# A change to a kernel

A Trainium2 kernel in raw Bass. Each change is traced through the code before it is run; then its result is given, and at the end why.

## The inputs

From the reference program:

~~~python
D_MODEL = 2048
BATCH = 1
SEQ = 128
DEPTH = 2
DEC_BATCH = 1
DEC_SEQ = 128
PAST_LEN = 128
GRID_W = 64
N_MIXERS = 2
N_HEADS = 16
HEAD_DIM = D_MODEL // N_HEADS
NA_ROWS_MAX = 8
NA_COLS = 16
RPB_R = 2 * NA_ROWS_MAX - 1
RPB_C = 2 * NA_COLS - 1
S5_CH = 16
S5_GROUPS = D_MODEL // S5_CH
S5_P = 64
Q_BLOCK = 128
EPS = 1e-6
DT_MIN = 0.001
DT_MAX = 0.1
kernel_name = "hybrid_na_s5_prefix_denoise_step"
_drawn_inputs = setup_inputs
def setup_inputs(seed: int = 0) -> dict:
    key = jax.random.key(seed)
    ks = jax.random.split(key, 32)
    f32 = jnp.float32
    d = D_MODEL
    sd = d ** -0.5
    def nrm(k, shape, s=1.0):
        return jax.random.normal(k, shape, f32) * s
    n_idx = jnp.arange(S5_P, dtype=f32)
    return {
        "x_prompt": nrm(ks[0], (BATCH, SEQ, d)),
        "x_sample": nrm(ks[1], (DEC_BATCH, DEC_SEQ, d)),
        "cache_l0_k": nrm(ks[2], (DEC_BATCH, PAST_LEN, N_HEADS, HEAD_DIM)),
        "cache_l0_v": nrm(ks[3], (DEC_BATCH, PAST_LEN, N_HEADS, HEAD_DIM)),
        "state_l1_s5": nrm(ks[4], (DEC_BATCH, 2, 2, S5_GROUPS, S5_P), 0.5),
        "c": nrm(ks[5], (DEC_BATCH, d)),
        "c_ctx": nrm(ks[6], (d,)),
        "l0_norm_g": 1.0 + nrm(ks[7], (d,), 0.1),
        "l0_w_ada": nrm(ks[8], (d, 3 * d), 0.5 * sd),
        "l0_b_ada": nrm(ks[9], (3 * d,), 0.01),
        "l0_w_in": nrm(ks[10], (d, 4 * d), sd),
        "l0_rpb": nrm(ks[11], (N_HEADS, RPB_R, RPB_C), 0.1),
        "l0_w_out": nrm(ks[12], (d, d), sd),
        "l1_norm_g": 1.0 + nrm(ks[13], (d,), 0.1),
        "l1_w_ada": nrm(ks[14], (d, 3 * d), 0.5 * sd),
        "l1_b_ada": nrm(ks[15], (3 * d,), 0.01),
        "l1_w_in": nrm(ks[16], (d, 2 * d), sd),
        "l1_a_re": -0.5 + nrm(ks[17], (2, S5_GROUPS, S5_P), 0.01),
        "l1_a_im": jnp.pi * n_idx + nrm(ks[18], (2, S5_GROUPS, S5_P), 0.01),
        "l1_log_dt": jax.random.uniform(ks[19], (2, S5_GROUPS), f32,
                                        minval=math.log(DT_MIN), maxval=math.log(DT_MAX)),
        "l1_b_re": nrm(ks[20], (2, S5_GROUPS, S5_P, S5_CH), (2.0 * S5_CH) ** -0.5),
        "l1_b_im": nrm(ks[21], (2, S5_GROUPS, S5_P, S5_CH), (2.0 * S5_CH) ** -0.5),
        "l1_c_re": nrm(ks[22], (2, S5_GROUPS, S5_CH, S5_P), (2.0 * S5_P) ** -0.5),
        "l1_c_im": nrm(ks[23], (2, S5_GROUPS, S5_CH, S5_P), (2.0 * S5_P) ** -0.5),
        "l1_d": nrm(ks[24], (d,)),
        "l1_w_glu": nrm(ks[25], (d, d), sd),
        "l1_b_glu": nrm(ks[26], (d,), 0.01),
        "l1_w_out": nrm(ks[27], (d, d), sd),
        "final_norm_g": 1.0 + nrm(ks[28], (d,), 0.1),
    }
def setup_inputs(seed=0):
    import zlib
    import numpy as np
    out = dict(_drawn_inputs(seed))
    spreads = {}
    factors = {'cache_l0_k': 2.937,
     'l0_b_ada': 4.257,
     'l0_rpb': 64.0,
     'l1_b_ada': 3.047,
     'l1_a_re': 20.615,
     'l1_b_glu': 64.0,
     'l1_c_re': 3.219,
     'l1_c_im': 3.234}
    for name, (base, spread) in spreads.items():
        noise = np.random.default_rng([zlib.crc32(name.encode()), seed]).standard_normal(out[name].shape)
        drawn = base * np.exp(spread * noise) if base else spread * noise
        out[name] = __import__('jax').numpy.asarray(drawn.astype(out[name].dtype))
    for name, factor in factors.items():
        out[name] = (out[name] * factor).astype(out[name].dtype)
    return out
~~~

## The kernel

This version passes the check below. Parts that the changes do not touch are left out, as marked.

~~~python
import math
from contextlib import ExitStack
import concourse.bass as bass
from concourse import mybir
import numpy as np
F32 = mybir.dt.float32
F32R = mybir.dt.float32r
ALU = mybir.AluOpType
ACT = mybir.ActivationFunctionType
AX = mybir.AxisListType.X
P = 128
D = 2048
KT = D // P
NS = 2
BN = 512
CK = 4
NCK = KT // CK
# ... lines 18 to 21 left out
GRID_W, NA_COLS, NA_ROWS = 64, 16, 8
NEG = -1e30
S5G, S5P, S5C = 128, 64, 16
CH = 4
NCH = P // CH
# ... lines 27 to 33 left out
B_IN0, B_OUT0, B_IN1, B_GLU, B_OUT1, B_END = 0, 16, 20, 28, 32, 36
EARLY = 8
E_SLOTS = 6
N_EARLY = EARLY * NCK
# ... lines 38 to 41 left out
TG = KT // 2
STAGES = (B_IN0, B_OUT0, B_IN1, B_GLU, B_OUT1)
# ... lines 44 to 59 left out
FIN_B = (7, 11, 15, B_IN1)
B_TURNS = B_GLU
ORDER_AT = tuple(UB * (B_IN1 + 1 + w) + 4 for w in range(NW))
# ... lines 63 to 86 left out
Y_AT = tuple(x + (4, 4, 3, 4)[w] for w, x in enumerate(HY_AT))
X_AT = ((), tuple(UB * B_OUT0 + u for u in (-4, -2, -1, 1, 1, 2, 3, 4)),
        tuple(UB * B_IN1 + u for u in (0, 0, 0, 1, 2, 3, 4, 5)),
# ... lines 90 to 108 left out
def pairs_at(g):
    return tuple(p for p in range(N_EARLY // 2) if (g == 0 or 2 * g - 3.2 <= pair_unit(p) - 0.25) and pair_unit(p) - 0.25 < 2 * g - 1.2)
# ... lines 111 to 114 left out
def s5_at(starts, n, k):
    return next(((w, k - x) for w, x in enumerate(starts) if 0 <= k - x < n), None)
def quarters_at(starts, k):
    return [(w, q) for w, x in enumerate(starts) for q in range(4) if x + (q // 2 if w == NW - 1 else q) == k]
def outputs_at(k):
    return [(w, k - x) for w, x in enumerate(Y_AT) if 0 <= k - x < 4]
def ahead(k):
    return [(i, g) for i, units in enumerate(X_AT) for g, x in enumerate(units) if x == k]
# ... lines 123 to 127 left out
ATT_HB = (11, 19, 23, 24, 25, 26, 29, 30, 30, 31)
def attention_at(k, what):
    i = ATTENTION.index(what)
    return next((hb for hb in range(4) if k == (32 * hb + ATT_HB[i] if hb else ATT_0[i])), None)
def splits_at(k):
    last = UB * (B_END - 1)
    if k < 29:
        return {21: (22,), 22: (23, 24), 23: (25,), 24: (26, 27), 25: (28,), 26: (29, 30), 27: (31,), 28: (32,)}.get(k, ())
    if k < last - 2:
        return (k + 4,)
    return {last - 2: (last + 2, last + 3), last - 1: (last + 4, last + 5), last: (last + 6, last + 7)}.get(k, ())
def acc_bank(b):
# ... lines 140 to 145 stand in the diff
    return sum(x <= b for x in FIN_B)
def ada_order(b):
    return sum(ada_beside(x) for x in range(b))
def build(nc, d):
    with ExitStack() as ctx:
        K = 1024
        def at(name, shape, off, dt=F32):
            return nc.alloc_sbuf_tensor_at(name, shape, dt, offset=16512 + off)
        def sem(name):
            return ctx.enter_context(nc.semaphore(name))
        raw = at("raw", [P, 4, CK * BN], 0)
# ... lines 157 to 162 stand in the diff
        X = at("X", [P, NS, D], 112 * K)
        gate = at("gate", [P, NS, D], 128 * K)
        WA = at("WA", [P, NS, D], 144 * K)
        m = 160 * K
        const = at("const", [P, 2 * P + 2 * KT], m)
        ident = const[:, 0:P]
        bT = const[:, P:P + 96].rearrange("p (a i) -> p a i", i=4)
        gT = const[:, P + 96:2 * P].rearrange("p (l k) -> p l k", k=KT)
        condT = const[:, 2 * P:].rearrange("p (k s) -> p k s", s=NS)
        coef = at("coef", [P, NW, 2, 2, 2 * GW], m + 2 * K)
        shT = at("shT", [P, 2, KT, NS], m + 6 * K + 768)
        gsT = at("gsT", [P, 2, KT, NS], m + 7 * K + 256)
        stat = at("stat", [P, 32], m + 7 * K + 640)
        modt = at("modt", [P, 64], m + 7 * K + 768)
        cT32 = at("cT32", [P, KT, 32], m + 8 * K)
# ... lines 178 to 181 left out
        early = [at(f"early{i}", [P, CK * BN], x) for i, x in enumerate((112 * K, 120 * K, ar, ar + 8 * K))]
# ... lines 183 to 207 left out
        ctab = [at(f"ctab{i}", [P, 2, CH, GQ, S5C], x) for i, x in enumerate((64 * K, 68 * K, ar, ar + 4 * K))]
# ... lines 209 to 213 left out
        hy = [at(f"hy{i}", [P, 2, 8, NCH, NS], x) for i, x in enumerate((ar + 16 * K, ar + 20 * K, ar + 24 * K, m + 8 * K))]
# ... lines 215 to 220 left out
        Y = at("Y", [P, NS, D], 48 * K)
        bglu = at("bglu", [P, D], ar)
        gfin = at("gfin", [P, D], ar + 8 * K)
        tg = at("tg", [P, 4, BN], ar + 16 * K)
        ps = ctx.enter_context(nc.psum_tensor("ps", [P, 8, BN], F32))
        band_d = nc.dram_tensor("band_scratch", (NW, 4, 4, 2, S5C, NDL * S5C), F32).ap()
        bt_d = nc.dram_tensor("btab_scratch", (NW, P, NR * 2 * P), F32).ap()
        ct_d = nc.dram_tensor("ctab_scratch", (NW, P, 4, 2 * CH * GQ * S5C), F32).ap()
        u_d = nc.dram_tensor("u_scratch", (NS * P, D), F32).ap()
        x_keep = nc.dram_tensor("x_keep", (P, NS * D), F32).ap()
        gate_d = nc.dram_tensor("gate_rows", (2, NS * D), F32).ap()
        y_d = nc.dram_tensor("y_scratch", (NS * P, D), F32).ap()
        s_const, s_pole, s_x = sem("const_in"), sem("poles_in"), sem("x_in")
# ... lines 234 to 246 stand in the diff
        s_ang, s_exp, s_pow = sem("s5_angles"), sem("s5_exp"), sem("s5_powers")
        s_pwb, s_pwc = sem("b_powers"), sem("c_powers")
        s_btm, s_btT, s_bs = sem("b_table"), sem("b_tr"), sem("b_staged")
        s_bsout = [sem(f"b_stored{i}") for i in range(2)]
        s_ctm, s_ends, s_bbm = sem("c_table"), sem("c_ends"), sem("bb_ready")
        s_ctout, s_dm, s_f = sem("c_stored"), sem("skip_in"), sem("s5_factors")
        s_band, s_bandsb, s_bandd, s_bandout = sem("band_pe"), sem("band_sb"), sem("band_d"), sem("band_stored")
        s_attin, s_kvout = sem("att_in"), sem("kv_out")
        s_qT, s_qTsb, s_kT, s_kTsb = sem("qT_pe"), sem("qT_sb"), sem("kT_pe"), sem("kT_sb")
        s_sc, s_sub, s_prob = sem("scores"), sem("scores_shifted"), sem("probs")
        s_pT, s_pTsb, s_pv, s_og = sem("pT_pe"), sem("pT_sb"), sem("pv"), sem("gated_o")
# ... lines 258 to 276 left out
        def entering(w, q):
            xs = slice(16 * q, 16 * q + 16)
            first = h0[:, w, :, xs].rearrange("p i (x s) -> p i x s", s=NS)
            src = sb[:, w % 2, 0:NCH - 1, :, xs].rearrange("p k i (x s) -> p i x k s", s=NS)
            return hy[q], first, src
        def wait_evacuated(eng, b):
            if b < B_OUT0:
                eng.wait_ge(s_evA, NS * (b + 1))
            elif b < B_IN1:
                eng.wait_ge(s_evV, NS * (b - B_OUT0 + 1))
            elif b < B_GLU:
                eng.wait_ge(s_evA, NS * (B_OUT0 + b - B_IN1 + 1))
            else:
                eng.wait_ge(s_evV, NS * (B_IN1 - B_OUT0 + b - B_GLU + 1))
# ... lines 291 to 296 stand in the diff
        def chain(eng, s):
            n = [0]
            def mark(ins):
                n[0] += 1
                ins.then_inc(s, 1)
                eng.wait_ge(s, n[0])
            return mark
        @block.sync
        def _(sp):
            for st in range(NS):
                sp.dma_start(WA[:, st], d["x"][st]).then_inc(s_x, 16)
            def b_table_quarter(n):
                if n == 0:
                    for half in range(2):
                        sp.wait_ge(s_bsout[half], 16 * NQ)
                    sp.wait_ge(s_ctout, 16 * NQ)
                    sp.wait_ge(s_bandout, 128 * NW)
                if n >= 4:
                    sp.wait_ge(s_S, n - 3)
                sp.dma_start(btab[:, n % 4].rearrange("p r i c -> p (r i c)"),
                             bt_d[n // 4, :, n % 4 * 4 * 2 * P:(n % 4 + 1) * 4 * 2 * P]).then_inc(s_bt[n % 4], 16)
            def store_u(w):
                for st in range(NS):
                    sp.wait_ge(s_evA, NS * (B_OUT0 + w) + st + 1)
                    sp.dma_start(u_d[st * P:(st + 1) * P, w * BN:(w + 1) * BN], ub[w % 2][:, st]).then_inc(s_ubout[w % 2], 16)
            def load_u(w):
                sp.wait_ge(s_ubout[w % 2], 32 * (w // 2 + 1))
                if w == 0:
                    sp.wait_ge(s_adaout, GATE1 + 1)
                else:
                    sp.wait_ge(s_u2p, 2 * w)
                for gh in range(2):
                    for st in range(NS):
                        src = u_d[st * P:(st + 1) * P, w * BN:(w + 1) * BN]
                        sp.dma_start(u2[gh * M2 + st:(gh + 1) * M2:NS],
                                     src.rearrange("(k t) (e g c) -> k t e g c", t=CH, e=2, g=2)[:, :, :, gh]).then_inc(s_u2, 16)
            for g in range(B_END * NCK):
# ... lines 334 to 336 left out
                for e in [2 * p + i for p in pairs_at(g) for i in range(2)]:
                    if e >= E_SLOTS:
                        sp.wait_ge(s_ada0, e - E_SLOTS + 1)
                    dst, landed = early_slot(e)
                    sp.dma_start(dst, d["wada"][e // NCK, :, e % NCK]).then_inc(landed, 16)
                if g >= 4:
                    sp.wait_ge(s_wused, 2 * (g - 3))
                slot = w_slot(g)[0]
                sp.dma_start(raw[:, slot], d["w"][g]).then_inc(s_raw[slot], 16)
                for w in range(NW):
                    if g == NCK * (B_IN1 + w + 1) + 3:
                        store_u(w)
                    if g == NCK * (B_IN1 + w + 1) + 4:
                        load_u(w)
                b, half = (g // NCK - 1, 1) if g % NCK == 1 else (g // NCK, 0)
# ... lines 352 to 362 stand in the diff
            sp.dma_start(d["y"][1, :, 0:2 * BN], X[:, 1, 0:2 * BN]).then_inc(s_out, 16)
            sp.wait_ge(s_out, 48)
        @block.gpsimd
        def _(pool):
            seq = chain(pool, s_pool)
            for name, dst in (("ldt", tmp[:, 0]), ("are", tmp[:, 1]), ("aim", tmp[:, 2])):
                pool.dma_start(dst, d[name]).then_inc(s_pole, 16)
            pool.dma_start(dm[:], d["dm"][0]).then_inc(s_dm, 16)
            seq(nc.gpsimd.memset(bbf[:], 0.0))
            seq(nc.gpsimd.memset(bbb[:], 0.0))
            fwd, bwd = slice(0, S5P), slice(S5P, P)
            def b_inputs(n):
# ... lines 375 to 385 left out
                pool.wait_ge(s_pwc, n + 1)
            def quarter(n):
                w = n // 4
                if n >= 1 and n % 4 == 0:
                    store_bands(w - 1)
                    pool.dma_start(dm[:], d["dm"][w]).then_inc(s_dm, 16)
                pool.wait_ge(s_bbm, n + 1)
                if n >= 1:
                    pool.wait_ge(s_band, n)
                    pool.wait_ge(s_ctout, 16 * n)
                seq(nc.gpsimd.tensor_copy(bbf[fwd], bb[fwd]))
                seq(nc.gpsimd.tensor_copy(bbb[bwd], bb[bwd]))
# ... lines 398 to 403 stand in the diff
                    last = nc.gpsimd.tensor_scalar(ce[:, 1, j], par[:, 3], -1.0, None, ALU.mult)
                    if j == 0:
                        seq(last)
                last.then_inc(s_ends, 1)
                pool.wait_ge(s_ends, n + 1)
                pool.wait_ge(s_ctm, 2 * (n + 1))
                pool.dma_start(ct_d[w, :, n % 4].rearrange("p (i x) -> p i x", i=2),
                               ce[:, :, 1:CH + 1].rearrange("p i t g c -> p i (t g c)")).then_inc(s_ctout, 16)
                if n + 1 < NQ:
                    c_inputs(n + 1)
            def store_bands(w):
                pool.wait_ge(s_bandd, 4 * (w + 1))
# ... lines 416 to 427 left out
                pool.wait_ge(s_growout, 32 * (lay + 1))
            def gate_load(lay):
                pool.dma_start(gate[:].rearrange("p s c -> p (s c)"), gate_d[lay].partition_broadcast(P)).then_inc(s_gatein, 16)
            def attention_inputs(hb):
                for name, dst in (("bias", bias_b), ("kcT", kc_b), ("vc", vc_b)):
                    pool.dma_start(dst[:], d[name][hb]).then_inc(s_attin, 16)
            gate_bias(0)
            b_inputs(0)
            c_inputs(0)
            for hb in range(NH // HB):
                if hb >= 1:
# ... lines 439 to 455 stand in the diff
            pool.wait_ge(s_kvout, 16 * 8)
            for st in range(NS):
                pool.dma_start(X[:, st], d["x"][st]).then_inc(s_x2in, 16)
            quarter(12)
            for i in range(1, 4):
                quarter(12 + i)
            store_bands(NW - 1)
            for half in range(2):
                pool.wait_ge(s_bsout[half], 16 * NQ)
            for w in range(NW):
                for src, dst, ri, sign in ((0, 0, 0, 1.0), (0, 1, 1, 1.0), (1, 0, 1, -1.0), (1, 1, 0, 1.0)):
                    o = coef[:, w, dst, src].rearrange("p (x s) -> p x s", s=NS)
                    power = apw[:, ri, CH, w * GW:(w + 1) * GW].unsqueeze(2).to_broadcast([P, GW, NS])
                    last = nc.gpsimd.tensor_scalar(o, power, sign, None, ALU.mult)
                    if (w, src, dst) != (NW - 1, 1, 1):
# ... lines 471 to 496 left out
            def entering_backward(w):
# ... lines 498 to 500 left out
                for q in range(4):
# ... lines 502 to 506 left out
                    pool.wait_ge(s_wused, HY_AT[w] + q + 1)
                    dst, first, src = entering(w, q)
                    nc.gpsimd.tensor_copy(dst[S5P:P, :, :, NCH - 1], first[S5P:P])
                    nc.gpsimd.tensor_copy(dst[S5P:P, :, :, 0:NCH - 1], src[S5P:P, :, :, ::-1]).then_inc(s_hyb, 1)
# ... lines 511 to 540 left out
            gate_load(1)
# ... lines 542 to 549 left out
        def _(pe):
            mm = nc.tensor.matmul
            tr = nc.tensor.transpose
            def ada_tile(kt, rhs):
                for j in range(4):
                    last = mm(ps[32 * j:32 * j + 32, 4], cT32[:, kt], rhs[:, j * BN:(j + 1) * BN],
                              start=kt == 0, stop=kt == KT - 1)
                return last
            pe.wait_ge(s_cond, 1)
            def ada_early(p):
                for e in (2 * p, 2 * p + 1):
# ... lines 561 to 564 left out
                    src, landed = early_slot(e)
                    pe.wait_ge(landed, 16 * (e // E_SLOTS + 1))
                    for i in range(CK):
                        kt = e % NCK * CK + i
                        for j in range(4):
                            c0 = i * BN + j * P
                            last = mm(ps[32 * j:32 * j + 32, 4, 0:P], cT32[:, kt], src[:, c0:c0 + P],
                                      start=kt == 0, stop=kt == KT - 1)
                    last.then_inc(s_ada0, 1)
# ... lines 574 to 578 left out
            def tables(k):
                for n in range(NQ):
                    units = table_units(n)
                    for half in range(2):
                        if k == transposed_at(n)[half]:
                            if half == 0:
# ... lines 585 to 589 left out
                                if n >= 3:
                                    pe.wait_ge(s_og, 2 * min(n // 3, 4))
# ... lines 592 to 601 left out
                            for r in range(2):
                                for ri in range(2):
                                    c0 = (2 * r + ri) * P
                                    src = bt[:, ri, 4 * half + 2 * r:4 * half + 2 * r + 2].rearrange("p e c -> p (e c)")
                                    last = tr(ps[:, table_bank(n, half), c0:c0 + P], src, ident[:])
# ... lines 607 to 625 left out
            def transposed(i, g):
                n = TG * i + g
                src = (WA, WA, WA, Y, WA)[i]
                if i == 0:
                    pe.wait_ge(s_xn, g // 2 + 1)
                if i == 1:
                    pe.wait_ge(s_og, 2 * (g // 2 + 1) if g < 4 else 8)
# ... lines 633 to 652 left out
                for k in range(2):
                    for st in range(NS):
                        last = tr(ps[:, x_bank(n), (2 * k + st) * P:(2 * k + st + 1) * P],
                                  src[:, st, (2 * g + k) * P:(2 * g + k + 1) * P], ident[:])
                last.then_inc(s_tp, 1)
            def unit(k0, b, u):
# ... lines 659 to 662 left out
                elif u == 0 and b >= T_IN0:
                    wait_evacuated(pe, b - 3 if b in (T_IN0, T_IN0 + 1, B_TURNS + 3, B_TURNS + 4) else b - 2)
                pe.wait_ge(s_lo, k0 + 1)
                if u == UB - 1 and (B_OUT0 <= b < B_IN1 or b >= B_OUT1):
# ... lines 667 to 670 left out
                last.then_inc(s_wused, 1)
            def products(k0, b, u, streams):
                hi, slot = whi_at(k0), w_slot(k0 // 2)[0]
                for k in range(2):
                    kt = 2 * u + k
                    for st in streams:
                        acc = ps[:, acc_bank(b) + st]
                        mm(acc, xhi[:, kt, st], hi[:, k], start=kt == 0, stop=False)
                        mm(acc, xhi[:, kt, st], wlo[:, slot, k0 % 2, k], start=False, stop=False)
                        last = mm(acc, xlo[:, kt, st], hi[:, k], start=False, stop=kt == KT - 1)
# ... lines 681 to 689 left out
            def q_or_k(src, dst_bank, s):
                for st in range(NS):
                    for h in range(HB):
                        last = tr(ps[:, dst_bank + st, h * P:(h + 1) * P], src[:, st, h * P:(h + 1) * P], ident[:])
                last.then_inc(s, 1)
            def attention(k, b):
                hb = attention_at(k, "q")
                if hb is not None:
# ... lines 698 to 700 left out
                    if hb >= 1:
                        pe.wait_ge(s_og, 2 * hb)
# ... lines 703 to 745 left out
                    for h in range(HB):
                        c = slice(h * P, (h + 1) * P)
                        mm(ps[:, 5, c], pT[:, 0, c], qkvz[:, 2, 0, c], start=True, stop=True)
                        mm(ps[:, 6, c], pT[:, 1, c], qkvz[:, 2, 1, c], start=True, stop=False)
                        last = mm(ps[:, 6, c], pT[:, 2, c], vc_b[:, c], start=False, stop=True)
                    last.then_inc(s_pv, 1)
            def modulation(b, u):
                if b in (FIN_B[SHIFT1], FIN_B[SCALE1]) and u == 3:
                    pe.wait_ge(s_adasb, EARLY + fins(b) - 1)
                    pe.wait_ge(s_sub, 3 * (b // 4 + 1))
                    for i in range(4):
# ... lines 757 to 763 stand in the diff
                        if n == KT * SHIFT1:
# ... lines 765 to 772 stand in the diff
                    pe.wait_ge(s_adaout, fins(B_END))
                else:
                    pe.wait_ge(s_uTsb, 2 * w)
                for i in range(2):
                    for v in range(4):
                        last = tr(ps[:, 5 + i, v * P:(v + 1) * P], u2p[:, 4 * i + v], ident[:])
                    last.then_inc(s_uT, 1)
            def s5_sums(w, q):
                n = 4 * w + q
                if q == 0:
                    pe.wait_ge(s_uTsb, 2 * (w + 1))
                pe.wait_ge(s_bt[q], 16 * (w + 1))
                if n >= 1:
                    pe.wait_ge(s_Ssb, 4 * n)
                for ri in range(2):
                    for k in range(4):
                        for e in range(2):
                            h = slice(e * M2, (e + 1) * M2)
                            c0 = (4 * ri + k) * M2
                            last = mm(ps[:, (4, 7)[e], c0:c0 + M2], btab[h, q, k, ri],
# ... lines 793 to 835 left out
            for k in range(NU - UB):
                b, u = place(k)
                if u == 0 and b == B_IN1:
# ... lines 839 to 842 left out
                for p in range(2, N_EARLY // 2):
# ... lines 844 to 855 left out
        def _(act):
            af = nc.scalar.activation
# ... lines 858 to 860 left out
            af(cT32[:, :, 0:NS], condT[:], ACT.Silu).then_inc(s_cond, 1)
            def square_sums(src, c, junk, before, added=None):
                for st in range(NS):
# ... lines 864 to 867 left out
                    af(junk(st), src[:, st, c * BN:(c + 1) * BN], ACT.Square,
# ... lines 869 to 871 left out
            def junk_wa(st):
                return WA[:, st, 0:BN]
            def root(i):
                act.wait_ge(s_rstd, 2 * i + 1)
                af(stat[:, 8 * i + 4:8 * i + 6], stat[:, 8 * i + 2:8 * i + 4], ACT.Sqrt).then_inc(s_stat, 1)
                act.wait_ge(s_rstd, 2 * i + 2)
            def scale_rows(i, src, dst, blocks):
                for c in blocks:
                    cols = slice(c * BN, (c + 1) * BN)
                    for st in range(NS):
                        last = af(dst[:, st, cols], src[:, st, cols], ACT.Copy, scale=stat[:, 8 * i + 6 + st:8 * i + 7 + st])
                    last.then_inc(s_xn, 1)
            def poles():
                act.wait_ge(s_pole, 16 * 3)
                af(tmp[:, 3], tmp[:, 0], ACT.Exp).then_inc(s_exp, 1)
            def pole_angles():
                act.wait_ge(s_ang, 1)
                af(tmp[:, 5], tmp[:, 4], ACT.Exp)
                af(tmp[:, 9], tmp[:, 8], ACT.Sin)
                af(tmp[:, 10], tmp[:, 8], ACT.Sin, scale=0.5).then_inc(s_mag, 1)
            def adasb_early(c):
                act.wait_ge(s_ada0, NCK * (c + 1))
                if c >= 2:
                    act.wait_ge(s_adaE, c - 1)
                af(adasb[:, c % 2, 0:P], ps[:, 4, 0:P], ACT.Copy).then_inc(s_adasb, 1)
            def tables(k):
                for n in range(NQ):
                    units = table_units(n)
                    for half in range(2):
                        if k == transposed_at(n)[half]:
# ... lines 902 to 904 left out
                            af(bs[:, half].rearrange("p x c -> p (x c)"), ps[:, table_bank(n, half)], ACT.Copy).then_inc(s_bs, 1)
                            c0 = (n % 4 * 2 + half) * BN
                            act.wait_ge(s_bs, 2 * n + half + 1)
                            act.dma_start(bt_d[n // 4, :, c0:c0 + BN], bs[:, half].rearrange("p x c -> p (x c)")).then_inc(s_bsout[half], 16)
                    if k == units[3]:
# ... lines 910 to 913 left out
                        af(bands[:, n % 4, :, CH - 1:NDL], bank[:, 0:P].rearrange("p (e k c) -> p e k c", e=2, c=S5C), ACT.Copy)
                        af(bands[:, n % 4, :, 0:CH - 1], bank[:, P:2 * P].rearrange("p (e k c) -> p e k c", e=2, c=S5C)[
                            :, :, 0:CH - 1], ACT.Copy).then_inc(s_bandsb, 1)
            act.wait_ge(s_x, 32)
            for c in range(NCK):
                square_sums(WA, c, junk_bank, NS * c)
            act.wait_ge(s_stat, 8)
            root(0)
            scale_rows(0, WA, WA, (0,))
            poles()
            def split(k):
                g = k // 2
                slot, loads = w_slot(g)
                act.wait_ge(s_raw[slot], 16 * loads)
                last = NU - UB
                if 4 <= k < last:
                    act.wait_ge(s_wused, k - 3)
                if k >= last + 4:
                    act.wait_ge(s_wused, k - 7)
                src = raw[:, slot, (k % 2) * 2 * BN:(k % 2 + 1) * 2 * BN]
                af(whi_at(k).rearrange("p k c -> p (k c)"), src, ACT.Copy).then_inc(s_hi, 1)
            def high(i, g):
# ... lines 936 to 940 left out
                elif i in (0, 2):
# ... lines 942 to 945 left out
                    for k in range(2):
                        for st in range(NS):
                            kt = 2 * g + k
                            x = ps[:, x_bank(n), (2 * k + st) * P:(2 * k + st + 1) * P]
                            last = af(x, x, ACT.Identity, bias=shT[:, i // 2, kt, st:st + 1],
# ... lines 951 to 953 left out
                af(xhi[:, 2 * g:2 * g + 2].rearrange("p k s c -> p (k s c)"), ps[:, x_bank(n)], ACT.Copy).then_inc(s_xhi, 1)
            def evacuate_in0(b):
                hb, j = b // 4, b % 4
                if hb >= 1:
                    if j == 0:
                        act.wait_ge(s_qT, hb)
                    elif j == 1:
                        act.wait_ge(s_kT, hb)
                        act.wait_ge(s_kvout, 32 * hb)
                    elif j == 2:
                        act.wait_ge(s_pv, hb)
                        act.wait_ge(s_kvout, 32 * hb)
                    else:
                        act.wait_ge(s_og, 2 * hb)
                for st in range(NS):
                    af(qkvz[:, j, st], ps[:, acc_bank(b) + st], ACT.Silu if j == 3 else ACT.Copy).then_inc(s_evA, 1)
            def attention(k):
                hb = attention_at(k, "q")
                if hb is not None:
# ... lines 973 to 976 left out
                    for st in range(NS):
                        af(qT[:, st], ps[:, (5 if hb else 4) + st], ACT.Copy, scale=QSCALE).then_inc(s_qTsb, 1)
                hb = attention_at(k, "k")
                if hb is not None:
                    act.wait_ge(s_kT, hb + 1)
                    for st in range(NS):
                        af(kT[:, st], ps[:, 5 + st], ACT.Copy).then_inc(s_kTsb, 1)
                hb = attention_at(k, "exp")
                if hb is not None:
                    for i in range(3):
                        act.wait_ge(s_sub, 3 * hb + i + 1)
                        af(pr[:, i], pr[:, i], ACT.Exp).then_inc(s_prob, 1)
                hb = attention_at(k, "pT")
                if hb is not None:
# ... lines 991 to 993 left out
                    for i in range(3):
                        af(pT[:, i], ps[:, 5 + i], ACT.Copy).then_inc(s_pTsb, 1)
            def s5_ordered(w):
# ... lines 997 to 1001 left out
                for e in range(2):
                    dst = u2p[:].rearrange("p v (e t c) -> p v e t c", e=2, t=CH)[:, :, e]
                    af(dst, u2[:, :, e].rearrange("p t (v c) -> p v t c", c=S5C), ACT.Copy).then_inc(s_u2p, 1)
            def s5_transposed(w, i):
                act.wait_ge(s_uT, 2 * w + i + 1)
                dst = utf[:, w].rearrange("p (g v) m -> p v g m", g=2)[:, 4 * i:4 * i + 4]
                af(dst, ps[:, 5 + i].rearrange("p (v g m) -> p v g m", v=4, g=2), ACT.Copy).then_inc(s_uTsb, 1)
            def s5_sums(w, q):
# ... lines 1010 to 1019 left out
                for e in range(2):
                    bank = ps[:, (4, 7)[e]].rearrange("p (i r k s) -> p i r k s", i=2, r=4, s=NS)
                    dst = sb[:, w % 2, :, :, 16 * q:16 * q + 16].rearrange("p k i (r e s) -> p i r e k s", e=2, s=NS)[:, :, :, e]
                    nc.scalar.copy(dst[0:S5P], bank[0:S5P]).then_inc(s_Ssb, 1)
                    nc.scalar.copy(dst[S5P:P], bank[S5P:P, :, :, ::-1]).then_inc(s_Ssb, 1)
            def s5_entering(w, q):
# ... lines 1026 to 1032 left out
                dst, first, src = entering(w, q)
                fwd, bwd = dst[0:S5P], dst[S5P:P]
                af(fwd[:, :, :, 0], first[0:S5P], ACT.Copy)
                if w == NW - 1:
                    af(bwd[:, :, :, NCH - 1], first[S5P:P], ACT.Copy)
                    nc.scalar.copy(bwd[:, :, :, 0:NCH - 1], src[S5P:P, :, :, ::-1])
                nc.scalar.copy(fwd[:, :, :, 1:NCH], src[0:S5P]).then_inc(s_hy, 1)
            def s5_outputs(w, q):
# ... lines 1041 to 1045 left out
                dst = ys[:, :, 64 * q:64 * q + 64].rearrange("p t (r c) -> p t r c", r=4)
                af(dst, bank.rearrange("p (r t c) -> p t r c", r=4, t=CH), ACT.Gelu_apprx_tanh).then_inc(s_ysb, 1)
                if q == 3:
                    act.wait_ge(s_ysb, n + 1)
                    for e in range(2):
                        c0 = w * BN + e * 256
                        for st in range(NS):
                            act.dma_start(y_d[st * P:(st + 1) * P, c0:c0 + 256].rearrange("(k t) c -> k t c", t=CH),
                                          ys[e * M2 + st:(e + 1) * M2:NS]).then_inc(s_yout, 16)
            def s5_beside(k):
# ... lines 1056 to 1066 left out
                if k == Y_AT[NW - 1] + 4:
                    act.wait_ge(s_fsT, 1)
                    act.wait_ge(s_y, 4 * NW)
                    af(fso[:].rearrange("p i c -> p (i c)"), ps[:, 6, 0:2 * P], ACT.Copy).then_inc(s_fso, 1)
            adasb_early(0)
            split(0)
            high(0, 0)
            pole_angles()
            scale_rows(0, WA, WA, (1,))
            for k in range(NU):
# ... lines 1077 to 1080 left out
                if k >= T_IN0 * (EARLY - 1) and k != UB * B_IN1 - 1:
                    for x in splits_at(k):
                        split(x)
                if u == 0 and b in (FIN_B[SHIFT1], FIN_B[SCALE1]):
                    act.wait_ge(s_ada1, KT * fins(b))
                    if b == FIN_B[SCALE1]:
                        act.wait_ge(s_adafin, 1)
                    af(adasb[:, 0], ps[:, 4], ACT.Copy).then_inc(s_adasb, 1)
                if k < T_IN0 * (EARLY - 1) and k % T_IN0 == 0:
                    split(k + 1)
                if eighth_at(k):
                    adasb_early(eighth_at(k))
                    split(k + 1)
                    high(0, eighth_at(k))
                    split(k + 2)
                if k in (5, 11):
                    scale_rows(0, WA, WA, (k // 6 + 2,))
# ... lines 1098 to 1100 left out
                if u == UB - 1:
                    if b < B_GLU and not B_OUT0 <= b < B_IN1:
                        act.wait_ge(s_wused, k + 1)
                    if b < B_OUT0:
                        evacuate_in0(b)
                    if B_IN1 <= b < B_IN1 + NW:
                        w = b - B_IN1
                        if w >= 2:
                            act.wait_ge(s_ubout[w % 2], 32 * (w // 2))
                        for st in range(NS):
                            af(ub[w % 2][:, st], ps[:, acc_bank(b) + st], ACT.Copy).then_inc(s_evA, 1)
                    if b == B_IN1 + NW:
                        for i in range(2):
                            act.wait_ge(s_ubout[i], 32 * NW // 2)
# ... lines 1115 to 1121 stand in the diff
                            af(unused[:], ident[:, 0:1], ACT.Sqrt)
                        square_sums(X, b % 4, junk_wa, 9 * (1 + n // 4) + NS * (n % 4), n)
                    if b == B_IN1 - 1:
                        act.wait_ge(s_stat, 17)
                        root(1)
                        scale_rows(1, X, WA, (1, 3))
                    if B_GLU <= b < B_OUT1:
                        for st in range(NS):
                            n = NS * (b - B_GLU) + st
                            act.wait_ge(s_evV, NS * (B_IN1 - B_OUT0) + n + 1)
                            if n >= 2:
                                act.wait_ge(s_g, n - 1)
                            af(tg[:, 2 + st], tg[:, st], ACT.Sigmoid).then_inc(s_gsig, 1)
                    if k + 1 == UB * B_IN1:
                        for g in range(AHEAD):
                            high(STAGES.index(B_IN1), g)
                        split(k + 4)
            af(unused[:], ident[:, 0:1], ACT.Sqrt)
            c = NCK - 1
            for st in range(NS):
                act.wait_ge(s_x2, NS * 7 + st + 1)
                act.wait_ge(s_stat, 24 + 2 * st)
                af(junk_wa(st), X[:, st, c * BN:(c + 1) * BN], ACT.Square,
                   accum_out=stat[:, 24 + NS * c + st:25 + NS * c + st]).then_inc(s_stat, 1)
                act.wait_ge(s_rstd, 5 + 2 * st)
                af(stat[:, 20 + st:21 + st], stat[:, 18 + st:19 + st], ACT.Sqrt).then_inc(s_stat, 1)
            act.wait_ge(s_rstd, 8)
            act.wait_ge(s_xg, NCK + 1)
            af(X[:, 1, c * BN:(c + 1) * BN], Y[:, 1, c * BN:(c + 1) * BN], ACT.Copy, scale=stat[:, 23:24]).then_inc(s_finA, 1)
# ... lines 1151 to 1154 left out
        def _(dve):
# ... lines 1156 to 1227 left out
            def b_table(n, ri):
                def times(dst, power, v):
                    return tt(dst.rearrange("p (g t c) -> p g t c", t=CH, c=S5C),
# ... lines 1231 to 1237 left out
            def c_table(n, ri):
# ... lines 1239 to 1244 left out
                def times(dst, power, v):
                    return tt(dst.rearrange("p (t g c) -> p t g c", t=CH, c=S5C),
# ... lines 1247 to 1287 left out
            def split(k):
                g = k // 2
                slot = w_slot(g)[0]
                dve.wait_ge(s_hi, k + 1)
                src = raw[:, slot, (k % 2) * 2 * BN:(k % 2 + 1) * 2 * BN]
                tt(wlo[:, slot, k % 2].rearrange("p k c -> p (k c)"), src,
                   whi_at(k).rearrange("p k c -> p (k c)").bitcast(F32), ALU.subtract).then_inc(s_lo, 1)
# ... lines 1295 to 1313 left out
            def attention(k):
# ... lines 1315 to 1337 left out
                if hb is not None:
                    dve.wait_ge(s_pv, hb + 1)
                    if hb >= 1:
                        dve.wait_ge(s_og, 2 * hb)
# ... lines 1342 to 1345 left out
                if hb is not None:
                    for st in range(NS):
                        dve.wait_ge(s_evA, NS * (4 * hb + 3) + st + 1)
                        tt(WA[:, st, hb * BN:(hb + 1) * BN], tmo[:, st], qkvz[:, 3, st], ALU.mult).then_inc(s_og, 1)
            def modulation(b, u):
                if u == 1 and b in (FIN_B[GATE0], FIN_B[GATE1]):
                    lay = (FIN_B[GATE0], FIN_B[GATE1]).index(b)
                    dve.wait_ge(s_ada1, KT * fins(b))
                    dve.wait_ge(s_bg, 16 * (lay + 1))
                    tt(bgate[:], ps[:, 4], bgate[:], ALU.add).then_inc(s_adaout, 1)
                if u == 4 and b in (FIN_B[SHIFT1], FIN_B[SCALE1]):
# ... lines 1357 to 1363 left out
                    else:
                        t = modt[:, 0:KT * NS]
                        seq(tt(t.rearrange("p (j i s) -> p j i s", i=4, s=NS), val, bias, ALU.add))
                        gain = gT[:, 1].unsqueeze(2).to_broadcast([P, KT, NS])
                        nc.vector.scalar_tensor_tensor(gsT[:, 1], t.rearrange("p (k s) -> p k s", s=NS), 1.0, gain,
                                                       ALU.add, ALU.mult).then_inc(s_adaout, 1)
            def residual(b, lay, buf):
                c0 = b % 4 * BN
                dve.wait_ge(s_gatein, 16 * (lay + 1))
                for st in range(NS):
                    if st == 0:
                        dve.wait_ge(s_first, 4 * lay + b % 4 + 1)
                    else:
                        dve.wait_ge(s_wused, UB * (b + 1))
                    tt(buf[:, st], ps[:, acc_bank(b) + st], gate[:, st, c0:c0 + BN], ALU.mult).then_inc(s_evV, 1)
                    dve.wait_ge(s_evV, NS * (b - B_OUT0 if b < B_IN1 else 8 + b - B_OUT1) + st + 1)
                    tt(X[:, st, c0:c0 + BN], X[:, st, c0:c0 + BN], buf[:, st], ALU.add).then_inc(s_x2, 1)
# ... lines 1381 to 1428 left out
            split(0)
            low(0, 0)
            for k in range(NU):
                s5_beside(k + 1)
                b, u = place(k)
                for i, g in ahead(k):
                    if i == 2 and g < AHEAD:
                        continue
                    if i == 2 and g % 2 == 0:
                        modulated(i, g)
                    low(i, g)
                if k >= T_IN0 * (EARLY - 1) and k != UB * B_IN1 - 1:
                    for x in splits_at(k):
                        split(x)
                modulation(b, u)
                if k in YZ_AT:
# ... lines 1445 to 1450 stand in the diff
                    dve.wait_ge(s_yz, w + 1)
                if k < T_IN0 * (EARLY - 1) and k % T_IN0 == 0:
                    split(k + 1)
# ... lines 1454 to 1462 stand in the diff
                    first_power()
                    power(1, 1)
                if k == 2:
                    power(2, 1)
                    power(2, 2)
                    factors()
                attention(k)
                tables(k)
                if u == UB - 1:
                    if B_OUT0 <= b < B_IN1:
                        if b == B_OUT0:
                            dve.wait_ge(s_x2in, 32)
                        residual(b, 0, pr)
                    if b == B_IN1 - 1:
                        mean_squares(1)
                        dve.wait_ge(s_rstd, 4)
                        for c in (0, 2):
                            cols = slice(c * BN, (c + 1) * BN)
                            for st in range(NS):
                                last = ts(WA[:, st, cols], X[:, st, cols], stat[:, 14 + st:15 + st], None, ALU.mult)
                            last.then_inc(s_xnv, 1)
                    if B_GLU <= b < B_OUT1:
                        c0 = (b - B_GLU) * BN
                        dve.wait_ge(s_wused, k + 1)
                        dve.wait_ge(s_vec, 32)
                        for st in range(NS):
                            n = NS * (b - B_GLU) + st
                            if n >= 2:
                                dve.wait_ge(s_gsig, n - 1)
                            tt(tg[:, st], ps[:, acc_bank(b) + st], bglu[:, c0:c0 + BN], ALU.add).then_inc(s_evV, 1)
                        for st in range(NS):
                            n = NS * (b - B_GLU) + st
                            dve.wait_ge(s_gsig, n + 1)
                            g_ = WA[:, st, c0:c0 + BN]
# ... lines 1497 to 1505 left out
                    if k + 1 == UB * B_IN1:
                        i = STAGES.index(B_IN1)
# ... lines 1508 to 1511 left out
                        split(k + 4)
            cols = slice((NCK - 1) * BN, NCK * BN)
            for st in range(NS):
                dve.wait_ge(s_last, st + 1)
                tt(tg[:, st], ps[:, acc_bank(B_END - 1) + st], gate[:, st, cols], ALU.mult).then_inc(s_evV, 1)
# ... lines 1517 to 1540 left out
def _lay_out(i):
# ... lines 1542 to 1544 left out
    order = [place(k) for k in range(NU)]
    w = w[[b for b, u in order], [u for b, u in order]].reshape(NU // 2, 2, P, 2 * BN).transpose(0, 2, 1, 3)
    early = i["l0_w_ada"][:, :2 * D].reshape(NCK, CK, P, 2, EARLY, 2 * P).transpose(4, 2, 0, 1, 3, 5)
    const = [np.eye(P, dtype=f), np.stack([i["l0_b_ada"], i["l1_b_ada"]]).reshape(96, P).T,
             np.stack([i["l0_norm_g"], i["l1_norm_g"]]).reshape(2 * KT, P).T,
             np.stack([i["c_ctx"], i["c"][0]]).reshape(NS, KT, P).transpose(2, 1, 0).reshape(P, KT * NS)]
    out = {
        "x": np.stack([i["x_prompt"][0], i["x_sample"][0]]),
        "w": w.reshape(NU // 2, P, CK * BN),
        "wada": early.reshape(EARLY, P, NCK, CK * BN),
        "const": np.concatenate(const, axis=1),
        "wadag": np.stack([a.reshape(KT, P, D).transpose(1, 0, 2) for a in (
            i["l0_w_ada"][:, 2 * D:], *np.split(i["l1_w_ada"], 3, axis=1))]),
# ... lines 1558 to 1573 left out
    c0 = np.clip(q % GRID_W - NA_COLS // 2, 0, GRID_W - NA_COLS)
    ok = (k % GRID_W >= c0) & (k % GRID_W < c0 + NA_COLS)
# ... lines 1576 to 1583 left out
    st = i["state_l1_s5"][0].reshape(2, 2, NW, 2, NR, S5P)
# ... lines 1585 to 1602 left out
~~~

## The check

Each version is built for the chip and then run in the instruction-level simulator with its race detector on. The run must end, and the outputs must be finite and agree with the reference within bounds. A version can fail by a data race, a semaphore race, a deadlock, NaN or inf, wrong values, a read of memory that it has not written, or a refusal by the build. The simulator fills memory that was never written with NaN and refuses most reads of bytes that still belong to an earlier tile.

## Change 1, to the kernel above

~~~diff
--- before.py
+++ after.py
@@ -140,6 +140,7 @@
     if b < T_IN0:
         return (0, 2, 6)[b]
     return 4 if b == B_TURNS + 2 else 2 * ((b + 1 + (b > B_TURNS + 2)) % 2)
+N_LATER = 4 * KT
 def x_bank(n):
     return X_BANK[n // TG][n % TG]
 def fins(b):
@@ -157,6 +158,7 @@
         whi = at("whi", [P, 4, 2, BN], 32 * K, F32R)
         wlo = at("wlo", [P, 4, 2, 2, BN], 0, F32R)
         araw = at("araw", [P, 2, CK * BN], 64 * K)
+        araw_l = [at(f"araw_l{i}", [P, CK * BN], x) for i, x in enumerate((176 * K, 188 * K))]
         whi_l = at("whi_l", [P, 4, 2, BN], 64 * K, F32R)
         xhi = at("xhi", [P, KT, NS, P], 80 * K, F32R)
         xlo = at("xlo", [P, KT, NS, P], 96 * K, F32R)
@@ -234,13 +236,14 @@
         s_early = [sem(f"early_in{i}") for i in range(4)]
         s_parb, s_parc = sem("b_params_in"), sem("c_params_in")
         s_raw = [sem(f"raw_in{i}") for i in range(4)]
-        s_araw = [sem(f"araw_in{i}") for i in range(2)]
+        s_araw = [sem(f"araw_in{i}") for i in range(4)]
         s_hi, s_lo, s_wused = sem("w_hi"), sem("w_lo"), sem("w_used")
         s_ada0, s_ada1 = sem("ada_early_used"), sem("ada_used")
         s_cz, s_cond, s_adasb = sem("cond_zero"), sem("cond_ready"), sem("ada_sb")
         s_adaE, s_adaEout = sem("ada_early_fin"), sem("ada_early_out")
         s_adafin, s_adaout, s_bg = sem("ada_fin"), sem("ada_out"), sem("bgate_in")
         s_growout, s_gatein = sem("gate_rows_stored"), sem("gate_in")
+        s_silu = sem("z_silu")
         s_evA, s_evV = sem("acc_evacuated_act"), sem("acc_evacuated_dve")
         s_tp, s_taff, s_xhi, s_xlo = sem("t_pe"), sem("t_affine"), sem("x_hi"), sem("x_lo")
         s_dve, s_pool = sem("dve_order"), sem("pool_order")
@@ -291,6 +294,10 @@
         def whi_at(k):
             first = UB * (B_END - 1)
             return whi_l[:, k - first] if first <= k < first + 4 else whi[:, k % 4]
+        def later_slot(n):
+            if n >= N_LATER - 2:
+                return araw_l[n % 2][:], s_araw[2 + n % 2], 1
+            return araw[:, n % 2], s_araw[n % 2], (N_EARLY + E_SLOTS - 1) // E_SLOTS + n // 2 + 1
         def early_slot(e):
             i = e % E_SLOTS
             return (araw[:, i], s_araw[i]) if i < 2 else (early[i - 2][:], s_early[i - 2])
@@ -352,11 +359,14 @@
                 if g % 2 == 1 and ada_beside(b):
                     for c in (2 * half, 2 * half + 1):
                         n = NCK * ada_order(b) + c
-                        if n >= 2:
+                        dst, landed, _ = later_slot(n)
+                        if n >= N_LATER - 2:
+                            sp.wait_ge(s_og, 8)
+                        elif n >= 2:
                             sp.wait_ge(s_ada1, n - 1)
                         else:
                             sp.wait_ge(s_ada0, N_EARLY - 1 + n)
-                        sp.dma_start(araw[:, n % 2], d["wadag"][n // KT, :, n % KT]).then_inc(s_araw[n % 2], 16)
+                        sp.dma_start(dst, d["wadag"][n // KT, :, n % KT]).then_inc(landed, 16)
             sp.wait_ge(s_fin, 1)
             sp.dma_start(d["y"][0], X[:, 0]).then_inc(s_out, 16)
             sp.wait_ge(s_fin, 2)
@@ -398,6 +408,8 @@
                 if n + 1 < NQ:
                     pool.wait_ge(s_btm, 2 * (n + 1))
                     b_inputs(n + 1)
+                if n == 1:
+                    attention_inputs(0)
                 pool.wait_ge(s_parc, 16 * (n + 1))
                 for j in (0, CH + 1):
                     seq(nc.gpsimd.tensor_copy(ce[:, 0, j], par[:, 2]))
@@ -439,17 +451,15 @@
                     pool.wait_ge(s_pv, hb)
                     attention_inputs(hb)
                 quarter(3 * hb)
-                if hb == 0:
-                    pool.wait_ge(s_wused, 20)
-                    attention_inputs(hb)
                 if hb == 2:
                     gate_rows(0)
                     gate_bias(1)
-                    gate_load(0)
                 quarter(3 * hb + 1)
                 pool.wait_ge(s_evA, NS * (4 * hb + 2))
                 pool.dma_start(d["new_k"][:, hb * BN:(hb + 1) * BN], qkvz[:, 1, 0]).then_inc(s_kvout, 16)
                 quarter(3 * hb + 2)
+                if hb == 3:
+                    gate_load(0)
                 pool.wait_ge(s_evA, NS * (4 * hb + 3))
                 pool.dma_start(d["new_v"][:, hb * BN:(hb + 1) * BN], qkvz[:, 2, 0]).then_inc(s_kvout, 16)
             pool.wait_ge(s_og, 8)
@@ -757,7 +767,7 @@
                         last = tr(ps[:, 7, i * P:(i + 1) * P], adasb[:, 0, i * P:(i + 1) * P], ident[:])
                     last.then_inc(s_adafin, 1)
                 if ada_beside(b) and u % 4 == 3:
-                    for c in (u // 2 - 1, u // 2):
+                    for c in (u // 2 - 1, u // 2) if b < B_IN1 - 1 else range(4 * (u // 7)):
                         n = NCK * ada_order(b) + c
                         if n == 0:
                             pe.wait_ge(s_qTsb, 2)
@@ -765,8 +775,9 @@
                             pe.wait_ge(s_adaout, GATE0 + 1)
                         elif n in (KT * SCALE1, KT * GATE1):
                             pe.wait_ge(s_adasb, EARLY + n // KT - 1)
-                        pe.wait_ge(s_araw[n % 2], 16 * ((N_EARLY + E_SLOTS - 1) // E_SLOTS + n // 2 + 1))
-                        ada_tile(n % KT, araw[:, n % 2]).then_inc(s_ada1, 1)
+                        src, landed, count = later_slot(n)
+                        pe.wait_ge(landed, 16 * count)
+                        ada_tile(n % KT, src).then_inc(s_ada1, 1)
             def s5_transposed(w):
                 pe.wait_ge(s_u2p, 2 * (w + 1))
                 if w == 0:
@@ -1115,7 +1126,13 @@
                     if B_IN1 + NW <= b < B_GLU:
                         c0 = (b - B_IN1 - NW) * BN
                         for st in range(NS):
-                            af(WA[:, st, c0:c0 + BN], ps[:, acc_bank(b) + st], ACT.Silu).then_inc(s_evA, 1)
+                            func = ACT.Silu if b == B_GLU - 1 else ACT.Copy
+                            af(WA[:, st, c0:c0 + BN], ps[:, acc_bank(b) + st], func).then_inc(s_evA, 1)
+                    if b == B_GLU - 1:
+                        wait_evacuated(act, B_GLU - 2)
+                        for st in range(NS):
+                            z = WA[:, st, 0:c0]
+                            af(z, z, ACT.Silu).then_inc(s_silu, 1)
                     if B_OUT0 <= b < B_IN1 or B_OUT1 <= b < B_END - 1:
                         n = b - B_OUT0 if b < B_IN1 else 4 + b - B_OUT1
                         if b % 4 == 3:
@@ -1445,6 +1462,7 @@
                     w = YZ_AT.index(k)
                     if w == 0:
                         wait_evacuated(dve, B_GLU - 1)
+                        dve.wait_ge(s_silu, NS)
                     dve.wait_ge(s_yin[w], 16)
                     cols = slice(w * BN, (w + 1) * BN)
                     tt(WA[:, :, cols], WA[:, :, cols], Y[:, :, cols], ALU.mult).then_inc(s_yz, 1)
@@ -1454,9 +1472,9 @@
                 if eighth_at(k):
                     c = eighth_at(k)
                     early_columns(c)
+                    split(k + 1)
                     if c % 2 == 0:
                         modulated(0, c)
-                    split(k + 1)
                     low(0, c)
                     split(k + 2)
                 if k == 0:
~~~

### Trace

1. Hunks in diff order.
 - `N_LATER = 4 * KT` = 64.
 - `araw_l`: two 8 KiB tiles at 176K and 188K, named views in the region of `ar`.
 - `s_araw` grows from 2 to 4 semaphores; `s_silu` is new.
 - `later_slot(n)` picks tile, semaphore and load count.
 - SP: the "wadag" loads use `later_slot`, and n >= 62 waits `s_og` 8 in place of `s_ada1`.
 - Pool: `attention_inputs(0)` moves into `quarter(1)` and `s_wused` 20 goes; `gate_load(0)` moves from hb 2 to hb 3.
 - PE: in block 19 the four ada tiles all issue at u = 7, bank 4.
 - ACT: z blocks 24..26 are copied, then Silu in place over WA columns 0:1536; block 27 gets Silu directly.
 - DVE: waits `s_silu`; `split(k + 1)` moves in front of `modulated(0, c)`.

2. `later_slot` counts. Early loads on araw slot 0 are e = 0, 6, ..., 30, which is six; slot 1 has e = 1, ..., 31, also six. `(N_EARLY + E_SLOTS - 1) // E_SLOTS` = 37 // 6 = 6. So n = 0 waits 16*7, n = 30 waits 16*22, n = 61 waits 16*37, all as before. n = 62 and 63 wait 16 on semaphores 2 and 3, each with one increment of 16. Each in-flight load has its own semaphore, as the Trainium skill's "DMA: Bandwidth & Descriptors" asks. No foreign increment can meet these waits.

3. Do all four tiles of the last ada block exist before PE needs them? FIN_B ends at B_IN1 = 20, and 64 tiles at four per block put n = 60..63 on block 19. At g = 79 (half 0), n = 60 and 61 wait `s_ada1` 59 and 60, which block 18 supplies (tiles 56..59 bring it to 60). At g = 81, b = 80 // 4 - 1 = 19 with half 1, so n = 62 and 63 wait `s_og` 8. That is the last attention group, due near k = 127, while the same g already waits `s_wused` 2*78 = 156. Nothing there depends on block 19's tiles, so the old dependence on `s_ada1` 61 and 62 disappears and no cycle arises.

4. PE: `range(4 * (u // 7))` is empty at u = 3 and 0..3 at u = 7, so n = 60, 61, 62, 63 run in order. kt = 12..15, and `stop` falls on 15. The group's `start` stays at n = 48, in an earlier block, and the bank is still 4. DVE reads it at block 20, u = 1 after `s_ada1` KT*fins(20) = 64. The special waits at KT*SCALE1 and KT*GATE1 are not among 60..63. The sum is complete, and its reader waits for all of it.

5. Does `araw_l` hit a live buffer? Tiles cover 176K-184K and 188K-196K. The offsets of the attention buffers are left out, as is `ar`. `s_og` 8 follows the final `tt(WA..., tmo..., qkvz[:, 3, st]...)`, which follows PV, the transposed probabilities and scores, so attention scratch is finished. One scratch survives: `residual(b, 0, pr)` uses `pr` in blocks 16..19, with `buf[:, st]` for two rows of 2 KiB, 4 KiB in all. The hole 184K-188K between the tiles is exactly 4 KiB, which fits that use, though `pr`'s offset is not printed. X, gate and WA end at 160K, and const through cT32 end at 170K, below the tiles. End of tile: 196K + 16512 bytes is below 224 KiB.

6. Possible later writers of those bytes. `load_u(0)`, whose buffer's offset is left out, waits `s_adaout` GATE1 + 1, which follows `s_ada1` 64, so it comes after PE's last read. Loads of `btab` wait stores of tables, and their trigger and offset are left out; by g = 83 SP has waited `s_wused` 160, meaning unit 159. No conflict is printed.

7. Pool: `attention_inputs(0)`. Removed: `pool.wait_ge(s_wused, 20)`. New predecessors: `s_bbm` 2, `s_band` 1, `s_ctout` 16, `s_btm` 4. Could the loads land in early tiles at `ar` and `ar + 8K` that PE still reads? Places of `bias_b`, `kc_b`, `vc_b` and `table_units` are left out. Only part of 16 KiB of `ar` holds early tiles, and attention has other scratch to share with them. The printed lines do not show an overlap; this remains a possible fault.

8. Could that move deadlock? DVE would need the bias for hb 0 while Pool waits `s_btm` 4 from DVE's own table 1. The bias is needed at a unit in `ATT_0`, left out. Tables with n >= 3 wait `s_og` 2*min(n//3, 4), so tables 0..2 belong around the first attention group and table 1 plausibly precedes its scores. `s_attin` still gains 48 per group in group order.

9. `gate_load(0)` now follows `quarter(11)`. `gate_rows(0)` still ends with `pool.wait_ge(s_growout, 32 * (lay + 1))`, earlier on Pool. Its reader waits `s_gatein` 16 in `residual`, and block 16's residual also waits `s_x2in`, which Pool issues later still. No earlier reader appears, so the delay only costs time.

10. Silu. At block 27 c0 = 3*512 = 1536. `wait_evacuated(act, 26)` gives `s_evA` >= 2*(16 + 6 + 1) = 46; the total is 32 + 8 + 8 = 48, so 46 means blocks 24..26 have landed, and all increments come from ACT. Block 27's writes touch columns 1536..2047, disjoint from z. Two rows give `s_silu` 2 = NS. DVE at w = 0 waits `s_evA` 48 and `s_silu` 2 before multiplying, so it can see neither raw z nor half a result. Silu runs once on each column.

11. DVE order: `split(k + 1)` needs `s_hi` k + 2. ACT issues that split right after `adasb_early(c)` and before `high(0, c)`, so it does not wait on `modulated`. `adasb_early` needs `s_adaE` c - 1, from an earlier `early_columns`. No cycle. The split writes only `wlo`.

12. The counts, accumulation and Silu ordering close. The riskiest new access is the pair of loads into `araw_l`; `sp.wait_ge(s_og, 8)` closes it against attention, with the 184K-188K hole for `pr`. The early `attention_inputs(0)` rests on left-out offsets and would show as a race. With no fault in the printed lines, the forecast is a pass.

Verdict before the run: it passes the check (chance of passing: 66 in 100).

### Result

The version failed with a data race.

~~~text
RaceCondition: Single-core race (core 0)
WRITE(bias_b_80) without proper synchronization with prior op WRITE(early3_74) that updates early_in3 to 80, but this WRITE only waited on early_in3 >= 64. Both are SDMA packets (numbered per (queue, engine) ring, over the whole run, in the order their producers registered them): prior is packets on HWDGE queue of SP (qSPDynamicHW) engines 0,1,2,3,4,5,6,7,8,9,10,11,12,13,14,15 (#41 on engine 0); current is packets on SWDGE queue 0 (qPoolDynamic) engines 0,1,2,3,4,5,6,7,8,9,10,11,12,13,14,15 (#11 on engine 0): different DMA queues, and nothing but a waited semaphore orders packets across queues [cut]
Prior Instruction I-198 :  SP DMACopy wait:S[ada_early_used]>=24 out=[dt.float32@early3_74_set:[[2048, 128], [1, 2048]]] in=[dt.float32@in_wada_set+7342080:[[8192, 128], [1, 2048]]] queue=qSPDynamicHW mode=Copy oob_is_err=True cce_op=AluOpType.bypass single_packet=False ant_dge_precooked=True  update:S[early_in3]+=16
Current Instruction I-740 :  PL DMACopy wait:S[b_powers]>=3 out=[dt.float32@bias_b_80_set:[[512, 128], [1, 512]]] in=[dt.float32@in_bias_set:[[512, 128], [1, 512]]] queue=qPoolDynamic mode=Copy oob_is_err=True cce_op=AluOpType.bypass single_packet=False ant_dge_precooked=False  update:S[att_in]+=16
~~~

## Trying a fix

Step 7 left this fault open. I-740, `bias_b`'s load, overlaps `early3`, whose fifth load (`e` = 29, I-198) brings `early_in3` to 80; Pool's waits guarantee only 64. Deleting `pool.wait_ge(s_wused, 20)` lost the order behind PE's reads too; the moved load needs that wait.

~~~diff
--- before.py
+++ after.py
@@ -410,4 +410,5 @@
                     b_inputs(n + 1)
                 if n == 1:
+                    pool.wait_ge(s_wused, 20)
                     attention_inputs(0)
                 pool.wait_ge(s_parc, 16 * (n + 1))
~~~

PE waits for every early load before using it, so 20 used units order all three attention inputs behind load and read, as before the change. The old wait stood ahead of all of `quarter(1)`, so no new cycle should come from units 0 to 19. The risk is a need for the bias before table 1 is ready, or a second fault at `araw_l`, whose neighbours are left out. Chance of passing: 74 in 100.

The patched version passed the check.

The run confirms that a wait for `s_wused` 20 just ahead of `attention_inputs(0)` ends the race; the patched version was not run on a chip. It cures the fault and keeps the move into `quarter(1)`. It gives up the overlap of these loads, and of the rest of `quarter(1)`, with units 0 to 19. That 20 units cover `e` = 29 rests on the left-out `pair_unit`; the passing runs bear it out. No run tested the other hunks alone.

## Why change 1 failed

The rule is the Trainium skill's ("DMA: Bandwidth & Descriptors"): the completion semaphore is what orders a DMA's write after another DMA's, and sharing an engine or a queue is no substitute; across queues, as here, nothing but a waited semaphore orders the two. Before the change, PE's count of used units stood between the last early tile's use and Pool's load: PE waits for a tile to land, reads it, and raises the count later in its program. A chip could be harmed too: bias and ada weights could overwrite each other (not run).

The trace in hindsight. Step 7 reached the place and let it go. It asked whether the loads could land in early tiles that PE still reads, then ended on "remains a possible fault", and step 12 forecast a pass.

Group 0 has no earlier attention group to wait for, so a wait on PE's progress had to guard earlier users of the space. The printed early tiles at `ar` and `ar + 8 * K`, read in `ada_early`, are the evident candidates. None of the waits that step 7 listed, `s_bbm`, `s_band`, `s_ctout`, `s_btm`, is `s_ada0`, the count that PE raises when it has used an early tile, or `s_wused`, which the patched version waits for again. Step 7 did not ask whether any of them implies that use. Step 12 then called the loads into `araw_l` the riskiest new access; the access that raced was the load into `bias_b`.

Step 7's "Only part of 16 KiB of `ar` holds early tiles" is also wrong: two tiles of 4 * 512 fp32 are 8 KiB each and fill all 16 KiB. The counts in steps 2 and 10 stand on a recount. So do those in step 3, except that its `80 // 4` should read 81 // 4 (the quotient is the same) and that its assignment of tiles to blocks rests on `ada_beside`, which is not printed.

To carry over. When a change moves a load earlier and deletes the wait in front of it, find which earlier user of the space that wait retired, and check that the remaining waits together imply that user's last load and last read.
